# A change to a kernel

A Trainium2 kernel in raw Bass. Each change is traced through the code before it is run; then its result is given, and at the end why.

## The inputs

From the reference program:

~~~python
D_MODEL = 1024
BATCH = 1
SEQ = 2048
DEPTH = 2
DEC_BATCH = 8
DEC_SEQ = 4
PAST_LEN = 4096
PAGE_SIZE = 128
HEAD_DIM = 128
H_A = 4
H_B = 4
H_C = 4
H_D = 4
W_A = H_A * HEAD_DIM
W_B = H_B * HEAD_DIM
W_C = H_C * HEAD_DIM
W_D = H_D * HEAD_DIM
CONV_W = 4
CHUNK = 64
Q_BLOCK = 128
D_BRANCHES = ((128, 1), (512, 4), (2048, 16))
D_WIN_MAX = 2048
RET_DECAY_EXP0 = 5.0
ALIBI_MAX_BIAS = 8.0
FORGET_BIAS_INIT = 3.0
EPS = 1e-6
N_EVEN = (DEPTH + 1) // 2
N_ODD = DEPTH // 2
EVEN_SPLITS = (W_A, W_A, W_A, W_A, H_A, H_A, W_B, W_B, W_B, W_B)
ODD_SPLITS = (W_C, W_C, W_C, W_C, H_C, W_D, W_D, W_D, W_D)
EVEN_IN = 4 * W_A + 2 * H_A + 4 * W_B
ODD_IN = 4 * W_C + H_C + 4 * W_D
kernel_name = 'hybrid_deltanet_retention_fox_dilated_step'
F32 = jnp.float32
~~~

The reference program's inputs, by name, type and shape:

~~~text
x_prompt: float32 [1, 2048, 1024]
x_sample: float32 [8, 4, 1024]
cache_fox_k: float32 [320, 1, 128, 4, 128]
cache_fox_v: float32 [320, 1, 128, 4, 128]
cache_fox_logf: float32 [320, 1, 128, 4]
page_table: int32 [8, 32]
cache_win_k: float32 [1, 8, 2048, 4, 128]
cache_win_v: float32 [1, 8, 2048, 4, 128]
state_delta: float32 [1, 8, 4, 128, 128]
state_delta_conv: float32 [1, 8, 3, 1536]
state_ret: float32 [1, 8, 4, 128, 128]
norm_even: float32 [1, 1024]
w_in_even: float32 [1, 1024, 4104]
conv_w: float32 [1, 4, 1536]
a_log: float32 [1, 4]
dt_bias: float32 [1, 4]
a_norm: float32 [1, 128]
b_norm: float32 [1, 512]
w_out_even: float32 [1, 1024, 1024]
norm_odd: float32 [1, 1024]
w_in_odd: float32 [1, 1024, 4100]
c_q_norm: float32 [1, 128]
c_k_norm: float32 [1, 128]
f_bias: float32 [1, 4]
d_q_norm: float32 [1, 128]
d_k_norm: float32 [1, 128]
w_out_odd: float32 [1, 1024, 1024]
~~~

## The kernel

This version passes the check below. Parts that the changes do not touch are left out, as marked.

~~~python
from contextlib import ExitStack
import numpy as np
import concourse.bass as bass
from concourse import mybir
from concourse.alu_op_type import AluOpType as ALU
F32 = mybir.dt.float32
I32 = mybir.dt.int32
ACT = mybir.ActivationFunctionType
X = mybir.AxisListType.X
P = 128
D_MODEL = 1024
KT = D_MODEL // P
T = 2048
TILES = T // P
B = 8
L = 4
TS = B * L
NT = T + TS
CH = 416
NC = NT // CH
H = 4
HD = H * P
G = 4
PAGE = 128
NPG = 32
NPHYS = 320
WBUF = 2048
WT = 7
# ... lines 29 to 34 left out
def shape_constants():
    i = np.arange(P)
    f = np.float32
    lower = i[:, None] > i[None, :]
    c = {
        "ident": np.eye(P), "ones": np.ones((P, P)),
        "not_lower": np.where(lower, 0, BIG), "not_causal": np.where(lower, BIG, 0),
# ... lines 42 to 44 left out
        c[f"under{2 * s}"] = (i[:, None] // (2 * s) == i[None, :] // (2 * s)) & (i[:, None] // s > i[None, :] // s)
    c["causal_bias"] = np.where(i[None, :] > i[:, None], -BIG, 0)
    c["later"] = lower
    s = np.arange(TS)
    same = s[:, None] // L == s[None, :] // L
    pad = lambda a: np.pad(a, ((0, P - a.shape[0]), (0, 0)))
    c["s_not_lower"] = pad(np.where(same & (s[:, None] > s[None, :]), 0, BIG))
    c["s_not_causal"] = pad(np.where(same & (s[:, None] <= s[None, :]), 0, BIG))
    c["s_last"] = pad(same & (s[None, :] % L == L - 1))
    c["s_prefix"] = pad(same & (s[:, None] <= s[None, :]))
# ... lines 55 to 62 stand in the diff
        n = ((d >= 0) & (d <= 128)).astype(int) + ((d >= 0) & (d <= 512) & (d % 4 == 0)) \
            + ((d >= 0) & (d <= 2048) & (d % 16 == 0))
        return n
    def bias(d, h):
        n = reach(d)
        return np.where(n > 0, np.log(np.maximum(n, 1)) - slope[h] * d, -BIG)
    new = np.stack([np.where(same, bias(s[None, :] - s[:, None], h), -BIG) for h in range(H)], 1)
    c["s_window"] = np.pad(new.reshape(TS, H * TS), ((0, P - TS), (0, 0)))
    rows = window_rows().reshape(WT, P)
    past = np.zeros((P, WT, H, L))
    for h in range(H):
        for q in range(L):
            past[:, :, h, q] = bias(WBUF + q - rows, h).T
    c["window_past"] = past.reshape(P, -1)
    names, cols, at = {}, [], 0
    for k, v in c.items():
        v = np.asarray(v, f)
# ... lines 80 to 82 left out
    pack = np.concatenate(cols, 1)
    m = np.arange(T)
    window = np.stack([bias(i[:, None] + (T - P) - m[None, :], h) for h in range(H)]).astype(f)
    lg = np.log1p(-np.exp2(-5.0 - np.arange(H, dtype=np.float64)))
    ret = np.zeros((H, P, RET), f)
    for h in range(H):
        d = i[None, :] - i[:, None]
        ret[h, :, 0:P] = np.where(d >= 0, np.exp(np.maximum(d, 0) * lg[h]) * SCALE, 0)
        ret[h, :, P:2 * P] = np.exp((i + 1.0) * lg[h])[None, :]
        ret[h, :, 256] = np.exp((P - 1.0 - i) * lg[h]) * SCALE
        ret[h, :, 257] = np.exp(P * lg[h])
        ds = s[None, :] - s[:, None]
        ret[h, :TS, 258:290] = np.where(same & (ds >= 0), np.exp(np.maximum(ds, 0) * lg[h]) * SCALE, 0)
        ret[h, :, 290:322] = np.exp((s % L + 1.0) * lg[h])[None, :]
        ret[h, :TS, 322] = np.exp((L - 1.0 - s % L) * lg[h]) * SCALE
        ret[h, :, 323] = np.exp(L * lg[h])
    reset = np.ones((1, NT), f)
    reset[0, 0:T:P] = 0
    reset[0, T::L] = 0
    return {"c_pack": pack, "c_window": window, "c_ret": ret, "c_reset": reset}, names
RET = 324
def window_rows():
    g = np.arange(96)[:, None] * 16 + np.arange(4)[None, :]
    return np.concatenate([g.reshape(-1), np.arange(1536, 2048)])
# ... lines 107 to 135 left out
def load_tokens(nc, k, io):
    with ExitStack() as c:
# ... lines 138 to 144 left out
        conv_rows = c.enter_context(nc.sbuf_tensor("conv_rows", [28, 3 * HD], F32))
# ... lines 146 to 170 left out
        def _(pe):
            pe.wait_ge(const_loaded, 16)
            pe.wait_ge(rows_loaded, 32)
            for j in range(12):
                last = pe.transpose(k.ps[2][:, j * 28:(j + 1) * 28], conv_rows[:, j * P:(j + 1) * P], k.c("ident")[0:28, 0:28])
            last.then_inc(rows_turned, 1)
            for t in range(TILES + 1):
                n = P if t < TILES else TS
                pe.wait_ge(x_loaded[t % SLOTS], 16 * (t // SLOTS + 1))
                for half, copied in ((0, left_copied), (1, right_copied)):
                    if t >= 1:
                        pe.wait_ge(copied, t)
                    for j in range(4):
                        kk = 4 * half + j
                        last = pe.transpose(k.ps[half][:, j * P:j * P + n], xrow[0:n, t % SLOTS, kk * P:(kk + 1) * P],
                                            k.c("ident")[0:n, 0:n])
# ... lines 187 to 197 left out
        def _(act):
            for t in range(TILES + 1):
                n = P if t < TILES else TS
                act.wait_ge(x_turned, 2 * t + 2)
                act.copy(k.xT[:, 4:8, t * P:t * P + n],
# ... lines 203 to 247 left out
def row_gates_even(nc, k, io):
    with ExitStack() as c:
# ... lines 250 to 255 left out
        rows = c.enter_context(nc.sbuf_tensor("rows", [36, NT], F32))
# ... lines 257 to 262 left out
        def _(sp):
# ... lines 264 to 269 left out
            sp.dma_start(io.scr_g, rows[HI, :]).then_inc(stored, 16)
            sp.wait_ge(stored, 16)
        @block.vector
        def _(dve):
# ... lines 274 to 276 left out
            for n in range(NC):
                dve.wait_ge(row_ready, n + 1)
                dve.tensor_tensor(rows[:, n * CH:(n + 1) * CH], k.ps[n % 2][0:36, 0:CH], k.rstd[0:36, n * CH:(n + 1) * CH],
                                  ALU.mult).then_inc(row_taken, 1)
            dve.wait_ge(a_step, 1)
            dve.tensor_scalar(rows[0:4, :], tmp[0:4, :], 0.5, 0.5, ALU.mult, ALU.add).then_inc(d_step, 1)
            dve.tensor_scalar(tmp2[HI, :], rows[HI, :], k.small[HI, 1:2], 0.0, ALU.add, ALU.max).then_inc(d_step, 1)
# ... lines 284 to 291 left out
            dve.tensor_tensor_scan(rows[HI, :], reset[HI, :], tmp2[HI, :], 0.0, ALU.mult, ALU.add).then_inc(d_step, 1)
# ... lines 293 to 300 left out
        def _(act):
            act.wait_ge(row_taken, NC)
            act.activation(tmp[0:4, :], rows[0:4, :], ACT.Tanh, scale=0.5).then_inc(a_step, 1)
            act.activation(tmp[HI, :], rows[HI, :], ACT.Abs, bias=k.small[HI, 1:2]).then_inc(a_step, 1)
# ... lines 305 to 310 left out
        def _(pe):
# ... lines 312 to 320 left out
            for half in range(2):
                pe.matmul(k.ps[2 + half][:, 0:324], k.c("ones"), k.zero[:, 0:324], start=True, stop=True)
                for t in range(9 * half, 17 if half else 9):
                    m = P if t < TILES else TS
                    a = 36 * (t - 9 * half)
                    last = pe.transpose(k.ps[2 + half][0:m, a:a + 36], rows[:, t * P:t * P + m], k.c("ident")[0:36, 0:36])
                last.then_inc(turned, 1)
    clear(nc, [w_loaded, w_zero, w_scaled, row_ready, row_taken, a_step, d_step, turned, cols_ready, stored])
def head_weights(k, io, branch, col, w_loaded, w_scaled):
# ... lines 330 to 333 left out
    def sync(sp):
        for m in range(4):
            sp.dma_start(k.w[:, :, m * P:(m + 1) * P], wv[:, :, bass.ds(col + offs[m], P)]).then_inc(w_loaded, 16)
# ... lines 337 to 341 left out
def project_head(nc, k, io, c, branch, h, dst):
    sem = lambda n: c.enter_context(nc.semaphore(f"{n}_{branch}"))
    w_loaded, w_scaled, proj_ready, proj_taken = sem("w_loaded"), sem("w_scaled"), sem("proj_ready"), sem("proj_taken")
    if branch in NEXT:
        col = (h + 1) * P + (h + 1) // H * (NEXT[branch] - HD)
# ... lines 347 to 357 left out
    def vector(dve, at):
        m, n = divmod(at, NC)
        dve.wait_ge(proj_ready, at + 1)
        for out, a, b in dst(m, n):
            r = k.rstd[:, n * CH + a:n * CH + b]
            src = k.ps[at % 2][:, a:b]
            if len(out.shape) == 3:
                r = r.rearrange("p (x y) -> p x y", y=L)
                src = src.rearrange("p (x y) -> p x y", y=L)
# ... lines 367 to 373 left out
        last = pe.matmul(k.ps[SUMS + n][:, 0:CH], k.c("ones"), src[:, n * CH:(n + 1) * CH], start=True, stop=True)
# ... lines 375 to 379 left out
class Order:
    def __init__(self, eng, sem):
        self.eng, self.sem, self.n = eng, sem, 0
    def after(self, ins):
        ins.then_inc(self.sem, 1)
        self.n += 1
        self.eng.wait_ge(self.sem, self.n)
def head_A(nc, k, io, h):
    with ExitStack() as c:
        sbuf = lambda n, s: c.enter_context(nc.sbuf_tensor(n, s, F32))[:]
        sem = lambda n: c.enter_context(nc.semaphore(n))
        raw = sbuf("raw", [P, 3, 3 + T + B * 7])
# ... lines 392 to 428 left out
        def _(sp):
            sp.dma_start(g_row, io.scr_g[bass.ds(h, 1), :].broadcast_to([P, NT])).then_inc(s["g_loaded"], 16)
# ... lines 431 to 437 left out
            sp.dma_start(S0, io.state_delta[0, :, bass.ds(h, 1), :, :].rearrange("b o k v -> k (b o) v")).then_inc(s["s_loaded"], 16)
# ... lines 439 to 441 left out
            sp.dma_start(io.out_delta_prompt[0, 0, bass.ds(h, 1)].rearrange("o k v -> (o k) v"), S[:, TILES % 2, :]).then_inc(s["out_stored"], 16)
            sp.wait_ge(s["sn_kept"], 1)
            sp.dma_start(io.out_delta_sample[0, :, bass.ds(h, 1), :, :].rearrange("b o k v -> k (b o) v"), S0).then_inc(s["out_stored"], 16)
            for i in range(2):
                sp.wait_ge(s["post_ready"], i + 1)
                sp.dma_start(io.scr_o[bass.ds(h, 1)].rearrange("o p n -> (o p) n")[:, parts[i]], O[:, parts[i]]).then_inc(s["out_stored"], 16)
# ... lines 448 to 452 left out
        def _(pe):
            def turn_conv(m):
# ... lines 455 to 457 left out
                pe.transpose(k.ps[7][0:27, 0:P], convo, k.c("ident")).then_inc(s["conv_turned"], 1)
# ... lines 459 to 595 left out
        def _(dve):
# ... lines 597 to 667 left out
            for gi, (t0, ng, w) in enumerate(groups):
# ... lines 669 to 695 left out
                def others():
                    kt = lambda ap: v3(ap, P)
# ... lines 698 to 726 left out
                take([cp(NTr, SUM), lambda h2, half: dve.tensor_tensor(part(X0, half), made(SUM, h2, half), hmask("ident", half), ALU.add)])
# ... lines 728 to 770 left out
        def _(act):
            for b in (h, h + H):
                for dst, src in ((io.out_win_k_sample, io.cache_win_k), (io.out_win_v_sample, io.cache_win_v)):
                    act.dma_start(dst[0, bass.ds(b, 1), 0:WBUF - L].rearrange("b (g r) h d -> (b g) (r h d)", g=28),
                                  src[0, bass.ds(b, 1), L:WBUF].rearrange("b (g r) h d -> (b g) (r h d)", g=28)).then_inc(k.windows_shifted, 16)
# ... lines 776 to 809 left out
            def keep_u(tile):
                act.wait_ge(s["u_made"], tile + 1)
                act.copy(u, u_bank).then_inc(s["u_kept"], 1)
            def keep_o(tile):
                act.wait_ge(s["o_made"], tile + 1)
                act.copy(O[:, tile * P:(tile + 1) * P], o_bank).then_inc(s["o_kept"], 1)
# ... lines 816 to 859 left out
            act.copy(u[0:TS, :], k.ps[0][0:TS, 0:P]).then_inc(s["u_kept"], 1)
            act.wait_ge(s["o_made"], TILES + 1)
            act.copy(O[:, T:NT], k.ps[1][:, 0:TS]).then_inc(s["o_kept"], 1)
# ... lines 863 to 868 left out
def head_B(nc, k, io, h):
    with ExitStack() as c:
        sbuf = lambda n, s: c.enter_context(nc.sbuf_tensor(n, s, F32))[:]
# ... lines 872 to 894 left out
        def _(sp):
            sp.dma_start(ret, io.c_ret[bass.ds(h, 1)].rearrange("o p n -> (o p) n")).then_inc(s["ret_loaded"], 16)
            sp.dma_start(R0, io.state_ret[0, :, bass.ds(h, 1), :, :].rearrange("b o k v -> k (b o) v")).then_inc(s["r0_loaded"], 16)
# ... lines 898 to 900 left out
            sp.dma_start(io.out_ret_prompt[0, 0, bass.ds(h, 1)].rearrange("o k v -> (o k) v"), R[:, TILES % 2, :]).then_inc(s["stored_b"], 16)
            sp.wait_ge(s["rn_kept"], 1)
            sp.dma_start(io.out_ret_sample[0, :, bass.ds(h, 1), :, :].rearrange("b o k v -> k (b o) v"), R0).then_inc(s["stored_b"], 16)
            for i in range(2):
                sp.wait_ge(s["post_b"], i + 1)
                sp.dma_start(io.scr_o[bass.ds(h + H, 1)].rearrange("o p n -> (o p) n")[:, parts[i]], O[:, parts[i]]).then_inc(s["stored_b"], 16)
# ... lines 907 to 1043 left out
        def _(act):
# ... lines 1045 to 1054 left out
            for tile in range(TILES + 1):
                n = P if tile < TILES else TS
                act.wait_ge(s["o_made"], tile + 1)
                act.copy(O[:, tile * P:tile * P + n], k.ps[6 + tile % 2][:, 0:n]).then_inc(s["o_kept_b"], 1)
# ... lines 1059 to 1164 left out
def row_gates_odd(nc, k, io):
    with ExitStack() as c:
# ... lines 1167 to 1172 left out
        rows = c.enter_context(nc.sbuf_tensor("frows", [4, NT], F32))
# ... lines 1174 to 1186 left out
        def _(dve):
# ... lines 1188 to 1190 left out
            for n in range(NC):
                dve.wait_ge(row_ready, n + 1)
                dve.tensor_tensor(rows[:, n * CH:(n + 1) * CH], k.ps[n % 2][0:4, 0:CH], k.rstd[0:4, n * CH:(n + 1) * CH],
                                  ALU.mult).then_inc(row_taken, 1)
            dve.wait_ge(a_step, 3)
            dve.tensor_scalar(rows[:, :], rows[:, :], k.small[0:4, 2:3], 0.0, ALU.add, ALU.min).then_inc(d_step, 1)
            dve.wait_ge(d_step, 1)
            dve.tensor_tensor(rows[:, :], rows[:, :], tmp[:, :], ALU.subtract).then_inc(d_step, 1)
            dve.wait_ge(d_step, 2)
            dve.tensor_tensor_scan(tmp[:, 0:T], one[:, :], rows[:, 0:T], 0.0, ALU.mult, ALU.add).then_inc(d_step, 1)
# ... lines 1201 to 1205 left out
        def _(act):
            act.wait_ge(row_taken, NC)
            act.activation(tmp[:, :], rows[:, :], ACT.Abs, bias=k.small[0:4, 2:3]).then_inc(a_step, 1)
# ... lines 1209 to 1213 left out
        def _(pe):
# ... lines 1215 to 1224 left out
            for t in range(TILES + 1):
                m = P if t < TILES else TS
                last = pe.transpose(k.ps[2][0:m, 4 * t:4 * t + 4], rows[:, t * P:t * P + m], k.c("ident")[0:4, 0:4])
            last.then_inc(turned, 1)
    clear(nc, [w_loaded, w_scaled, row_ready, row_taken, a_step, d_step, turned, cols_ready, stored])
def head_attention(nc, k, io, h, branch):
    with ExitStack() as c:
        sbuf = lambda n, s: c.enter_context(nc.sbuf_tensor(f"{n}{branch}", s, F32))[:]
        sem = lambda n: c.enter_context(nc.semaphore(f"{n}_{branch}"))
        fox = branch == "C"
        ktok, vtok = sbuf("ktok", [P, TILES + 1, P]), sbuf("vtok", [P, TILES + 1, P])
        bias = sbuf("bias", [P, T])
        sc = sbuf("sc", [P, 2, T])
        wt = sbuf("wt", [P, 2, G * P])
        otok = sbuf("otok", [P, 2, P])
        qgain = sbuf("qgain", [P, 1])
        cmax, stat = sbuf("cmax", [P, 3, G]), sbuf("stat", [P, 3, 3])
        sq = sc[:, 0:2, :].rearrange("p a n -> p (a n)")[:, 0:NT]
# ... lines 1243 to 1245 left out
        slots = [sc[:, 0, :], sc[:, 1, :], Q[:, 2, 0:T]]
        keep = k.foxs if fox else k.wins
        gq, gk = (k.vec[:, 1:2], k.vec[:, 2:3]) if fox else (k.vec[:, 3:4], k.vec[:, 4:5])
        w_sems, p_sync, p_pool, p_tensor, p_vector = project_head(
            nc, k, io, c, branch, h, lambda m, n: [(Q[:, m, n * CH:(n + 1) * CH], 0, CH)])
        names = ["bias_loaded", "sq_done", "ss_done", "ln_done", "root_done", "normed", "gate_done", "kv_turned", "kv_kept",
                 "scores_made", "scores_kept", "max_ready", "exp_done", "wt_made", "wt_kept_v", "wt_kept_s", "o_made",
# ... lines 1253 to 1255 left out
        kout, vout, ks, vs = ((io.out_fox_k_prompt[0, 0], io.out_fox_v_prompt[0, 0],
                               io.out_fox_k_sample.rearrange("b o l h d -> (b o l) h d"), io.out_fox_v_sample.rearrange("b o l h d -> (b o l) h d"))
                              if fox else (io.out_win_k_prompt[0, 0], io.out_win_v_prompt[0, 0], None, None))
# ... lines 1259 to 1265 left out
        def _(sp):
            src = io.scr_f[bass.ds(h, 1), :].broadcast_to([P, T]) if fox else io.c_window[bass.ds(h, 1)].rearrange("o p n -> (o p) n")
# ... lines 1268 to 1272 left out
            for dst, ap in ((kout, ktok), (vout, vtok)):
                sp.dma_start(dst[:, bass.ds(h, 1), :].rearrange("(t p) o d -> p t (o d)", p=P), ap[:, 0:TILES, :]).then_inc(s["stored"], 16)
            if fox:
                for dst, ap in ((ks, ktok), (vs, vtok)):
                    sp.dma_start(dst[:, bass.ds(h, 1), :].rearrange("t o d -> t (o d)"), ap[0:TS, TILES, :]).then_inc(s["stored"], 16)
            else:
                for dst, ap in ((io.out_win_k_sample, ktok), (io.out_win_v_sample, vtok)):
                    for b in range(B):
                        sp.dma_start(dst[0, b, WBUF - L:WBUF, bass.ds(h, 1), :].rearrange("l o d -> l (o d)"), ap[b * L:(b + 1) * L, TILES, :]).then_inc(s["stored"], 16)
            for a, b in ((0, TILES - 2), (TILES - 2, TILES)):
                sp.wait_ge(s["o_done"], b)
                sp.dma_start(io.scr_o[bass.ds(h + (0 if fox else H), 1)].rearrange("o p n -> (o p) n")[:, a * P:b * P],
                             O[:, a * P:b * P]).then_inc(s["stored"], 16)
            sp.wait_ge(s["stored"], 16 * (2 + (2 if fox else 2 * B) + 2))
# ... lines 1287 to 1290 left out
        def _(pe):
            def turn_kv(g):
# ... lines 1293 to 1296 left out
                for which in range(2):
# ... lines 1298 to 1300 left out
                    for t in ts:
                        w = P if t < TILES else TS
                        last = pe.transpose(k.ps[5 + which][0:w, (t % 4) * P:(t % 4 + 1) * P], Q[:, 1 + which, t * P:t * P + w], k.c("ident"))
# ... lines 1304 to 1316 left out
            def scores(i, ch):
# ... lines 1318 to 1320 left out
                diag = fox and ch == n_chunks[i] - 1
                last = pe.matmul(k.ps[ch][:, 0:n], Q[:, 0, i * P:(i + 1) * P], Q[:, 1, j * P:j * P + n], start=True, stop=not diag)
                if diag:
                    last = pe.matmul(k.ps[ch][:, n - P:n], k.c("ident"), k.c("causal_bias"), start=False, stop=True)
                last.then_inc(s["scores_made"], 1)
            def turn(i, ch):
# ... lines 1327 to 1331 left out
                for jj in range(in_chunk(i, ch)):
                    j = G * ch + jj
                    last = pe.transpose(k.ps[4 + at % 2][:, jj * P:(jj + 1) * P], slots[i % 3][:, j * P:(j + 1) * P], k.c("ident"))
                last.then_inc(s["wt_made"], 1)
            def weigh(i, ch):
                name, count = kept_by(i, ch)
                pe.wait_ge(s[name], count)
                if ch == 0 and i >= 2:
                    pe.wait_ge(s["otok_ready"], i - 1)
                for jj in range(in_chunk(i, ch)):
                    j = G * ch + jj
                    last = pe.matmul(k.ps[6 + i % 2][:, 0:P], wt[:, (first[i] + ch) % 2, jj * P:(jj + 1) * P], vtok[:, j, :],
                                     start=(j == 0), stop=(j == i))
                if ch == n_chunks[i] - 1:
                    last.then_inc(s["o_made"], 1)
            def turn_output(i):
# ... lines 1348 to 1350 left out
                pe.transpose(k.ps[6 + i % 2][:, P:2 * P], otok[:, i % 2, :], k.c("ident")).then_inc(s["o_turned"], 1)
            for i in range(2):
                scores(i, 0)
            for i in range(TILES):
                for step in range(steps(i)):
                    if i + 2 < TILES and step < n_chunks[i + 2]:
                        scores(i + 2, step)
                    if step == 0:
                        pe.wait_ge(s["exp_done"], i + 1)
                    if step < n_chunks[i]:
                        turn(i, step)
                    if 1 <= step <= n_chunks[i]:
                        weigh(i, step - 1)
# ... lines 1364 to 1367 left out
        def _(dve):
# ... lines 1369 to 1387 left out
            for which, src in ((0, Q[:, 0, T:NT]), (1, Q[:, 1, T:NT]), (2, Q[:, 3, T:NT])):
                dve.tensor_copy(keep[:, which, bass.ds(h, 1), :].rearrange("p o t -> p (o t)"), src)
            dve.tensor_copy((k.foxv if fox else k.winv)[:, bass.ds(h, 1), :].rearrange("t o d -> t (o d)"), vtok[0:TS, TILES, :])
            dve.wait_ge(s["bias_loaded"], 16)
            def soften(i, ch):
# ... lines 1393 to 1396 left out
                at = j * P + (0 if fox else T - (i + 1) * P)
                dve.tensor_tensor_reduce(slots[i % 3][:, j * P:j * P + n], k.ps[ch][:, 0:n], bias[:, at:at + n], 1.0, -3e38,
                                         ALU.add, ALU.max, cmax[:, i % 3, ch:ch + 1]).then_inc(s["scores_kept"], 1)
            def maximum(i):
                dve.wait_ge(s["scores_kept"], first[i] + n_chunks[i])
                d.after(dve.tensor_reduce(stat[:, i % 3, 0:1], cmax[:, i % 3, 0:n_chunks[i]], X, ALU.max))
# ... lines 1403 to 1406 left out
            for i in range(TILES + 1):
                for step in range(steps(i) if i < TILES else 3):
# ... lines 1409 to 1415 left out
                    if step == 0 and i:
                        dve.wait_ge(s["exp_done"], i)
# ... lines 1418 to 1429 left out
        def _(act):
# ... lines 1431 to 1439 left out
            def soft(i):
                n = (i + 1) * P
                act.wait_ge(s["max_ready"], i + 1)
                act.activation(slots[i % 3][:, 0:n], slots[i % 3][:, 0:n], ACT.Exp, bias=stat[:, i % 3, 0:1],
                               accum_out=stat[:, i % 3, 1:2]).then_inc(s["exp_done"], 1)
            soft(0)
            for i in range(TILES):
                if i + 1 < TILES:
                    soft(i + 1)
                for ch in range(2, n_chunks[i]):
# ... lines 1450 to 1452 left out
                    act.copy(wt[:, at % 2, 0:n], k.ps[4 + at % 2][:, 0:n]).then_inc(s["wt_kept_s"], 1)
    clear(nc, w_sems + list(s.values()))
def sample_new_scores(nc, k, io):
    with ExitStack() as c:
# ... lines 1457 to 1461 left out
        def _(pe):
            pe.matmul(k.ps[0][0:TS, 0:H], k.c("s_prefix")[0:TS, :], k.logf_cols[0:TS, TILES, :], start=True, stop=True).then_inc(prefix, 1)
            for f, keep in enumerate((k.foxs, k.wins)):
                for hh in range(H):
                    last = pe.matmul(k.ps[1 + f][0:TS, hh * TS:(hh + 1) * TS], keep[:, 1, hh, :], keep[:, 0, hh, :], start=True, stop=True)
                last.then_inc(dot, 1)
        @block.vector
        def _(dve):
            dve.memset(k.sc_all[:, :, :], -BIG)
            dve.memset(k.qpad[:, :, :, :], 0.0)
# ... lines 1472 to 1482 left out
def page_of(k, eng, b, p):
    return eng.value_load(k.pages[0:1, bass.ds(b * NPG + p, 1)], min_val=0, max_val=NPHYS - 1)
def load_first_keys(k, io, sp, b, loaded):
    for p in range(RING):
        page = page_of(k, sp, b, p)
        sp.dma_start(k.kring[:, p, :], io.cache_fox_k[bass.ds(page, 1)].rearrange("n o t h d -> (n o t) (h d)")).then_inc(loaded, 16)
# ... lines 1489 to 1493 left out
            def _(sp):
                load_first_keys(k, io, sp, 0, loaded)
        clear(nc, [loaded])
def sample_attention(nc, k, io, b):
    with ExitStack() as c:
        sbuf = lambda n, s: c.enter_context(nc.sbuf_tensor(n, s, F32))[:]
        sem = lambda n: c.enter_context(nc.semaphore(n))
        ITEMS = NPG + WT
        GR = 4 * H
# ... lines 1503 to 1509 stand in the diff
        lfp = sbuf("lfp", [NPG, PAGE * H])
        lft, pre, later, fbias = [sbuf(n, [P, H * NPG]) for n in ("lft", "pre", "later", "fbias")]
        mx, sm, mrow, mdiag, rs = sbuf("mx", [P, 2, GR]), sbuf("sm", [P, 2, GR]), sbuf("mrow", [GR, 2]), sbuf("mdiag", [GR, 2, GR]), sbuf("rs", [P, 2, GR])
        ov, res = srow, sbuf("res", [P, 2, GR])
        k_loaded = [sem(f"k_loaded{i}") for i in range(RING)]
        VG = 8
# ... lines 1516 to 1522 stand in the diff
        sc = k.sc_all
        kf, vf = io.cache_fox_k.rearrange("n o t h d -> n t (o h d)"), io.cache_fox_v.rearrange("n o t h d -> n t (o h d)")
        lf = io.cache_fox_logf.rearrange("n o t h -> n (o t h)")
        kw, vw = (a[0].rearrange("b r h d -> b r (h d)") for a in (io.cache_win_k, io.cache_win_v))
        by_act = lambda p: p % 2 == 1 or p >= 36
# ... lines 1528 to 1534 stand in the diff
                return src[bass.ds(b, 1), 512 * i:512 * (i + 1), :].rearrange("o (g r) c -> (o g) r c", r=16)[:, 0:4, :]
            return src[bass.ds(b, 1), 1536 + P * (i - 3):1536 + P * (i - 2), :].rearrange("o r c -> (o r) c")
        @block.sync
        def _(sp):
            for p in range(ITEMS):
                if p >= RING:
                    sp.wait_ge(s["k_turned"], p - RING + 1)
                if p < NPG:
                    page = page_of(k, sp, b, p)
                    if p >= RING:
                        sp.dma_start(kring[:, p % RING, :], kf[bass.ds(page, 1)].rearrange("o t c -> (o t) c")).then_inc(k_loaded[p % RING], 16)
                    if p % 2 == 0:
                        sp.dma_start(lfp[p:p + 1, :], lf[bass.ds(page, 1), :]).then_inc(s["lf_loaded"], 16)
                else:
                    sp.dma_start(kring[:, p % RING, :], window_tile(kw, p - NPG)).then_inc(k_loaded[p % RING], 16)
# ... lines 1550 to 1552 left out
        def _(pe):
            def turn_keys(p):
# ... lines 1555 to 1559 left out
                for hh in range(H):
                    last = pe.transpose(k.ps[p % 2][:, hh * P:(hh + 1) * P], kring[:, p % RING, hh * P:(hh + 1) * P], k.c("ident"))
                last.then_inc(s["k_turned"], 1)
            def score(g):
                for p in range(G * g, G * g + in_group(g)):
                    name, count = kept_by(p)
                    pe.wait_ge(s[name], count)
                if g == 0:
                    pe.wait_ge(s["q_ready"], 1)
                if g >= 2:
# ... lines 1570 to 1584 stand in the diff
                pe.transpose(small[f][0:GR, 0:P], mx[:, f, :], k.c("ident")).then_inc(s["max_turned"], 1)
            def spread_maxima(f):
                pe.wait_ge(s["max_diag"], f + 1)
                pe.matmul(small[f][:, P:P + GR], k.c("ones")[0:GR, :], mdiag[:, f, :], start=True, stop=True).then_inc(s["max_made"], 1)
            def output(f):
# ... lines 1590 to 1599 stand in the diff
                    score(p // G - 1)
                if p % G == 3 and p > G:
                    turn_scores(p // G - 1)
                if p == NPG + 2:
                    pe.wait_ge(s["lf_loaded"], 16 * NPG // 2)
                    pe.wait_ge(s["lf_loaded_s"], 16 * NPG // 2)
                    for hh in range(H):
                        last = pe.transpose(k.ps[6][:, hh * NPG:(hh + 1) * NPG], lfp.rearrange("p (t h) -> p h t", h=H)[:, hh, :], k.c("ident")[0:NPG, 0:NPG])
                    last.then_inc(s["lf_turned"], 1)
                if p == NPG + 4:
                    pe.wait_ge(s["later_ready"], 1)
                    pe.matmul(k.ps[7][:, 0:P], k.c("later"), lft, start=True, stop=False)
                    pe.matmul(k.ps[7][:, 0:P], k.c("ones"), later, start=False, stop=True).then_inc(s["fbias_made"], 1)
            score(GROUPS - 1)
            turn_scores(GROUPS - 2)
            turn_maxima(0)
            turn_scores(GROUPS - 1)
            spread_maxima(0)
            pe.wait_ge(s["exp_done"], 1)
# ... lines 1619 to 1635 stand in the diff
            g = p // G
            eng.wait_ge(s["k_turned"], p + 1)
            if g >= 2 and p % G < 2:
                eng.wait_ge(s["rows_made"], g - 1)
            copy(kt[:, g % 2, :, (p % G) * P:(p % G + 1) * P], k.ps[p % 2].rearrange("p (h t) -> p h t", h=H)).then_inc(s[kept], 1)
        @block.vector
        def _(dve):
# ... lines 1643 to 1655 stand in the diff
            p3 = pre.rearrange("p (h n) -> p h n", h=H)
            dve.tensor_tensor(later.rearrange("p (h n) -> p h n", h=H), repeat(p3[:, :, NPG - 1], 2, NPG), p3, ALU.subtract).then_inc(s["later_ready"], 1)
            dve.wait_ge(s["fbias_made"], 1)
            d.after(dve.tensor_copy(fbias, k.ps[7][:, 0:P]))
            def maxima(f):
                dve.tensor_reduce(mx[:, f, :], sc[:, parts[f], :].rearrange("p n g -> p g n"), X, ALU.max).then_inc(s["max_cols"], 1)
            def shift(f):
                dve.wait_ge(s["max_turned"], f + 1)
                d.after(dve.tensor_reduce(mrow[:, f:f + 1], small[f][0:GR, 0:P], X, ALU.max))
                dve.tensor_scalar(mdiag[:, f, :], k.c("ident")[0:GR, 0:GR], mrow[:, f:f + 1], None, ALU.mult).then_inc(s["max_diag"], 1)
                dve.wait_ge(s["max_made"], f + 1)
                n = parts[f].stop - parts[f].start
                dve.tensor_tensor(pr[:, parts[f], :], sc[:, parts[f], :], repeat(small[f][:, P:P + GR], 1, n), ALU.subtract).then_inc(s["shifted"], 1)
# ... lines 1669 to 1681 stand in the diff
            sums(0)
# ... lines 1683 to 1694 stand in the diff
        def _(act):
            def take_scores(g):
                act.wait_ge(s["rows_made"], g + 1)
# ... lines 1698 to 1704 stand in the diff
                    act.dma_start(vslot[p], vf[bass.ds(page, 1)].rearrange("o t c -> (o t) c")).then_inc(v_loaded[p // VG], 16)
                    if p % 2:
                        act.dma_start(lfp[p:p + 1, :], lf[bass.ds(page, 1), :]).then_inc(s["lf_loaded_s"], 16)
                else:
                    act.dma_start(vwin[:, p - NPG, :], window_tile(vw, p - NPG)).then_inc(s["vw_loaded"], 16)
            for p in range(ITEMS):
                if by_act(p):
                    take_keys(act, act.copy, p, "kt_kept_s")
                if p >= 2:
# ... lines 1714 to 1718 left out
            take_scores(GROUPS - 1)
            for f in range(2):
                act.wait_ge(s["shifted"], f + 1)
                act.activation(pr[:, parts[f], :], pr[:, parts[f], :], ACT.Exp).then_inc(s["exp_done"], 1)
# ... lines 1723 to 1731 left out
def write_tokens(nc, k, io):
    with ExitStack() as c:
# ... lines 1734 to 1739 left out
        def _(pe):
            for t in range(TILES + 1):
                n = P if t < TILES else TS
                for half, taken in ((0, left), (1, right)):
                    if t >= 2:
                        pe.wait_ge(taken, t - 1)
                    for j in range(4):
                        last = pe.transpose(k.ps[half + 2 * (t % 2)][0:n, j * P:(j + 1) * P], k.xT[:, 4 * half + j, t * P:t * P + n], k.c("ident"))
# ... lines 1748 to 1757 left out
        def _(act):
            for t in range(TILES + 1):
# ... lines 1760 to 1763 left out
                act.copy(row[0:n, t % SLOTS, 512:1024], k.ps[1 + 2 * (t % 2)][0:n, :]).then_inc(right, 1)
# ... lines 1765 to 1774 left out
def build(nc, io, const_names, stop=99):
    with ExitStack() as c:
        sb = lambda n, s, dt=F32: c.enter_context(nc.sbuf_tensor(n, s, dt))[:]
        k = Chip()
        width = io.c_pack.shape[1]
        k.xT, k.rstd = sb("xT", [P, KT, NT]), sb("rstd", [P, NT])
        k.pack = sb("pack", [P, width])
        k.c = lambda n: k.pack[:, const_names[n][0]:const_names[n][0] + const_names[n][1]]
        k.big = sb("big", [P, 4 * NT + KT * 4 * P + NT])
# ... lines 1784 to 1786 left out
        k.conv_cols, k.cw_head = sb("conv_cols", [P, 12, 28]), sb("cw_head", [P, 3, 4])
        k.gate_cols, k.logf_cols = sb("gate_cols", [P, 2, H, TILES + 1]), sb("logf_cols", [P, TILES + 1, H])
        k.g_even, k.g_odd, k.b_norm = sb("g_even", [P, KT]), sb("g_odd", [P, KT]), sb("b_norm", [P, H])
        k.vec, k.small, k.pages = sb("vec", [P, 5]), sb("small", [36, 4]), sb("pages", [1, B * NPG], I32)
        k.eps, k.one, k.zero = sb("eps", [P, 1]), sb("one", [P, 1]), sb("zero", [P, 324])
        k.ps4 = c.enter_context(nc.psum_tensor("ps0123", [P, 4 * 512], F32))[:]
        k.ps = [k.ps4[:, i * 512:(i + 1) * 512] for i in range(4)]
        k.ps += [c.enter_context(nc.psum_tensor(f"ps{i}", [P, 512], F32))[:] for i in range(4, 8)]
        with nc.semaphore("windows_shifted") as windows_shifted:
# ... lines 1796 to 1813 left out
            if stop > 3:
                output_projection(nc, k, io, 0)
                row_gates_odd(nc, k, io)
                k.foxs, k.wins = sb("foxs", [P, 3, H, TS]), sb("wins", [P, 3, H, TS])
                k.foxv, k.winv = sb("foxv", [TS, H, P]), sb("winv", [TS, H, P])
                k.snew, k.osample = sb("snew", [TS, 2, H, TS]), sb("osample", [P, 2 * H, TS])
            if stop > 4:
                with nc.Fori(0, H) as h:
                    head_attention(nc, k, io, h, "C")
            if stop > 5:
# ... lines 1824 to 1830 stand in the diff
                first_keys(nc, k, io)
                with nc.Fori(0, B) as b:
                    sample_attention(nc, k, io, b)
                store_sample_heads(nc, k, io)
                output_projection(nc, k, io, 1)
            if stop > 3:
                write_tokens(nc, k, io)
            with nc.Block() as block:
                @block.sync
# ... lines 1840 to 1844 left out
_OUTS = [("y_prompt", (1, T, D_MODEL)), ("y_sample", (B, L, D_MODEL)),
         ("fox_k_prompt", (1, 1, T, H, P)), ("fox_v_prompt", (1, 1, T, H, P)), ("fox_logf_prompt", (1, 1, T, H)),
         ("fox_k_sample", (B, 1, L, H, P)), ("fox_v_sample", (B, 1, L, H, P)), ("fox_logf_sample", (B, 1, L, H)),
         ("win_k_prompt", (1, 1, T, H, P)), ("win_v_prompt", (1, 1, T, H, P)),
         ("win_k_sample", (1, B, WBUF, H, P)), ("win_v_sample", (1, B, WBUF, H, P)),
         ("delta_prompt", (1, 1, H, P, P)), ("delta_conv_prompt", (1, 1, 3, 3 * HD)),
         ("delta_sample", (1, B, H, P, P)), ("delta_conv_sample", (1, B, 3, 3 * HD)),
# ... lines 1852 to 1906 left out
def declare(nc, inputs):
    tensors, arrays = {}, {}
    consts, names = shape_constants()
    given = {n: np.ascontiguousarray(inputs[n]) for n in _INS}
# ... lines 1911 to 1928 left out
~~~

## The check

Each version is built for the chip and then run in the instruction-level simulator with its race detector on. The run must end, and the outputs must be finite and agree with the reference within bounds. A version can fail by a data race, a semaphore race, a deadlock, NaN or inf, wrong values, a read of memory that it has not written, or a refusal by the build. The simulator fills memory that was never written with NaN and refuses most reads of bytes that still belong to an earlier tile.

## Change 1, to the kernel above

~~~diff
--- before.py
+++ after.py
@@ -55,8 +55,6 @@
     c["s_bias"] = pad(np.where(same & (s[:, None] <= s[None, :]), 0, -BIG))
     c["s_cols"] = np.broadcast_to((s[None, :] // L == np.arange(B)[:, None]).reshape(1, -1), (P, B * TS))
     c["s_rows"] = pad(s[:, None] // L == np.arange(B)[None, :])
-    r = np.arange(4 * H)
-    c["head_cols"] = pad((r[:, None] // L == np.arange(HD)[None, :] // P))
     c["page_reset"] = np.broadcast_to((np.arange(H * NPG) % NPG != 0)[None, :], (P, H * NPG))
     slope = 2.0 ** (-8.0 * np.arange(1, H + 1) / H)
     def reach(d):
@@ -1503,7 +1501,7 @@
         GROUPS = -(-ITEMS // G)
         FOX_GROUPS = NPG // G
         kring, kt = k.kring, sbuf("kt", [P, 2, H, G * P])
-        srow = sbuf("srow", [GR, 2, G * P])
+        srow = sbuf("srow", [P, 2, G * P])
         vwin = sbuf("vwin", [P, WT, HD])
         vslot = [k.big[:, i * HD:(i + 1) * HD] for i in range(28)] + [k.rstd[:, i * HD:(i + 1) * HD] for i in range(4)]
         pr = sbuf("pr", [P, NPG + 1 + WT + 1, GR])
@@ -1516,7 +1514,7 @@
         v_loaded = [sem(f"v_loaded{i}") for i in range(NPG // VG)]
         names = ["vw_loaded", "lf_loaded", "lf_loaded_s", "k_turned", "kt_kept_v", "kt_kept_s", "rows_made", "rows_kept",
                  "scores_turned", "q_ready", "lf_turned", "later_ready", "fbias_made", "max_cols", "max_turned",
-                 "max_diag", "max_made", "shifted", "exp_done", "sums_ready", "sums_made", "pv_made", "ov_ready", "ot_made",
+                 "max_diag", "max_made", "shifted", "exp_done", "sums_ready", "sums_made", "pv_made", "ov_ready", "ot_made", "scores_taken",
                  "next_keys", "order"]
         s = {n: sem(n) for n in names}
         block = c.enter_context(nc.Block())
@@ -1528,7 +1526,6 @@
         kept_by = lambda p: ("kt_kept_s" if by_act(p) else "kt_kept_v", sum(by_act(x) == by_act(p) for x in range(p + 1)))
         in_group = lambda g: min(G, ITEMS - G * g)
         parts = (slice(0, NPG + 1), slice(NPG + 1, NPG + 2 + WT))
-        scores_at = (k.ps[4], k.ps[5][:, 0:WT * GR])
         small = (k.ps[6], k.ps[7])
         def window_tile(src, i):
             if i < 3:
@@ -1570,15 +1567,15 @@
                     pe.wait_ge(s["rows_kept"], g - 1)
                 n = in_group(g) * P
                 for hh in range(H):
-                    last = pe.matmul(k.ps[2 + g % 2][0:GR, 0:n], k.qpad[:, int(g >= FOX_GROUPS), hh, :], kt[:, g % 2, hh, 0:n],
-                                     start=(hh == 0), stop=(hh == H - 1))
+                    last = pe.matmul(k.ps[2 + g % 2][32 * hh:32 * hh + 32, 0:n], k.qpad[:, int(g >= FOX_GROUPS), hh, :], kt[:, g % 2, hh, 0:n],
+                                     start=True, stop=True)
                 last.then_inc(s["rows_made"], 1)
             def turn_scores(g):
                 pe.wait_ge(s["rows_kept"], g + 1)
-                f = int(g >= FOX_GROUPS)
+                if g >= 2:
+                    pe.wait_ge(s["scores_taken"], g - 1)
                 for i in range(in_group(g)):
-                    at = GR * (G * g + i - NPG * f)
-                    last = pe.transpose(scores_at[f][:, at:at + GR], srow[:, g % 2, i * P:(i + 1) * P], k.c("ident")[0:GR, 0:GR])
+                    last = pe.transpose(k.ps[4 + g % 2][:, i * P:(i + 1) * P], srow[:, g % 2, i * P:(i + 1) * P], k.c("ident"))
                 last.then_inc(s["scores_turned"], 1)
             def turn_maxima(f):
                 pe.wait_ge(s["max_cols"], f + 1)
@@ -1590,10 +1587,12 @@
                 pe.wait_ge(s["sums_ready"], f + 1)
                 pe.matmul(k.ps[2 + f][:, 0:GR], k.c("ones"), sm[:, f, :], start=True, stop=True).then_inc(s["sums_made"], 1)
                 pe.wait_ge(s["ov_ready"], f + 1)
+                pe.transpose(k.ps[4 + f][:, 0:P], ov[:, f, 0:P], k.c("ident")).then_inc(s["ot_made"], 1)
+            def weigh(bank, weights, rows, start, stop):
                 for hh in range(H):
-                    last = pe.matmul(k.ps[4 + f][:, 0:GR], ov[:, f, hh * P:(hh + 1) * P], k.c("ident")[0:GR, 0:GR],
-                                     start=(hh == 0), stop=(hh == H - 1))
-                last.then_inc(s["ot_made"], 1)
+                    last = pe.matmul(bank[32 * hh:32 * hh + L, 0:P], weights[:, L * hh:L * hh + L], rows[:, hh * P:(hh + 1) * P],
+                                     start=start, stop=stop)
+                return last
             for p in range(ITEMS):
                 turn_keys(p)
                 if p % G == 1 and p > G:
@@ -1619,17 +1618,17 @@
             for p in range(NPG):
                 if p % VG == 0:
                     pe.wait_ge(v_loaded[p // VG], 16 * VG)
-                pe.matmul(k.ps[0][0:GR, :], pr[:, p, :], vslot[p], start=(p == 0), stop=False)
+                weigh(k.ps[0], pr[:, p, :], vslot[p], p == 0, False)
                 if p == 6:
                     turn_maxima(1)
                 if p == 12:
                     spread_maxima(1)
-            pe.matmul(k.ps[0][0:GR, :], pr[0:TS, NPG, :], k.foxv.rearrange("t h d -> t (h d)"), start=False, stop=True).then_inc(s["pv_made"], 1)
+            weigh(k.ps[0], pr[0:TS, NPG, :], k.foxv.rearrange("t h d -> t (h d)"), False, True).then_inc(s["pv_made"], 1)
             pe.wait_ge(s["exp_done"], 2)
             pe.wait_ge(s["vw_loaded"], 16 * WT)
             for i in range(WT):
-                pe.matmul(k.ps[1][0:GR, :], pr[:, NPG + 1 + i, :], vwin[:, i, :], start=(i == 0), stop=False)
-            pe.matmul(k.ps[1][0:GR, :], pr[0:TS, NPG + 1 + WT, :], k.winv.rearrange("t h d -> t (h d)"), start=False, stop=True).then_inc(s["pv_made"], 1)
+                weigh(k.ps[1], pr[:, NPG + 1 + i, :], vwin[:, i, :], i == 0, False)
+            weigh(k.ps[1], pr[0:TS, NPG + 1 + WT, :], k.winv.rearrange("t h d -> t (h d)"), False, True).then_inc(s["pv_made"], 1)
             output(0)
             output(1)
         def take_keys(eng, copy, p, kept):
@@ -1643,13 +1642,22 @@
             d = Order(dve, s["order"])
             for f, keep in enumerate((k.foxs, k.wins)):
                 for hh in range(H):
-                    last = dve.tensor_copy(k.qpad[:, f, hh, L * hh:L * hh + L], keep[:, 0, hh, bass.ds(b * L, L)])
+                    last = dve.tensor_copy(k.qpad[:, f, hh, 0:L], keep[:, 0, hh, bass.ds(b * L, L)])
             last.then_inc(s["q_ready"], 1)
             for f, blk in ((0, NPG), (1, NPG + 1 + WT)):
                 dve.tensor_copy(sc[0:TS, blk, :].rearrange("p (h q) -> p h q", h=H), k.snew[:, f, :, bass.ds(b * L, L)])
+            def take_columns(g):
+                f = int(g >= FOX_GROUPS)
+                n, at = in_group(g), G * g + f
+                dve.wait_ge(s["scores_turned"], g + 1)
+                dve.tensor_copy(sc[:, at:at + n, :].rearrange("p n (h q) -> p n h q", h=H),
+                                k.ps[4 + g % 2][:, 0:n * P].rearrange("p (n h c) -> p n h c", n=n, h=H)[:, :, :, 0:L]).then_inc(s["scores_taken"], 1)
             for p in range(ITEMS):
                 if not by_act(p):
                     take_keys(dve, dve.tensor_copy, p, "kt_kept_v")
+                if p % G == 0 and p >= 2 * G:
+                    take_columns(p // G - 2)
+            take_columns(GROUPS - 2)
             dve.wait_ge(s["lf_turned"], 1)
             d.after(dve.tensor_copy(lft, k.ps[6][:, 0:P]))
             d.after(dve.tensor_tensor_scan(pre, k.c("page_reset"), lft, 0.0, ALU.mult, ALU.add))
@@ -1669,13 +1677,15 @@
             def sums(f):
                 dve.wait_ge(s["exp_done"], f + 1)
                 dve.tensor_reduce(sm[:, f, :], pr[:, parts[f], :].rearrange("p n g -> p g n"), X, ALU.add).then_inc(s["sums_ready"], 1)
-            dve.wait_ge(s["scores_turned"], FOX_GROUPS)
-            d.after(dve.tensor_tensor(sc[:, 0:NPG, :].rearrange("p n (h q) -> p n h q", h=H), scores_at[0].rearrange("p (n h q) -> p n h q", n=NPG, h=H),
+            dve.wait_ge(s["scores_taken"], FOX_GROUPS)
+            fox = sc[:, 0:NPG, :].rearrange("p n (h q) -> p n h q", h=H)
+            d.after(dve.tensor_tensor(fox, fox,
                                       repeat(fbias.rearrange("p (h n) -> p n h", h=H), 3, L), ALU.add))
             maxima(0)
             shift(0)
-            dve.wait_ge(s["scores_turned"], GROUPS)
-            d.after(dve.tensor_tensor(sc[:, NPG + 1:NPG + 1 + WT, :], scores_at[1].rearrange("p (n g) -> p n g", n=WT),
+            take_columns(GROUPS - 1)
+            dve.wait_ge(s["scores_taken"], GROUPS)
+            d.after(dve.tensor_tensor(sc[:, NPG + 1:NPG + 1 + WT, :], sc[:, NPG + 1:NPG + 1 + WT, :],
                                       k.c("window_past").rearrange("p (n g) -> p n g", n=WT), ALU.add))
             maxima(1)
             shift(1)
@@ -1683,12 +1693,14 @@
             sums(1)
             for f in range(2):
                 dve.wait_ge(s["pv_made"], f + 1)
-                dve.tensor_tensor(ov[:, f, :], k.ps[f][0:GR, :], k.c("head_cols")[0:GR, :], ALU.mult).then_inc(s["ov_ready"], 1)
+                dve.tensor_copy(ov[:, f, 0:P], k.ps[f][:, 0:P]).then_inc(s["ov_ready"], 1)
             for f, keep in enumerate((k.foxs, k.wins)):
                 dve.wait_ge(s["sums_made"], f + 1)
                 d.after(dve.reciprocal(rs[:, f, :], k.ps[2 + f][:, 0:GR]))
                 dve.wait_ge(s["ot_made"], f + 1)
-                d.after(dve.tensor_tensor(res[:, f, :], k.ps[4 + f][:, 0:GR], rs[:, f, :], ALU.mult))
+                d.after(dve.tensor_tensor(res[:, f, :].rearrange("p (h q) -> p h q", h=H),
+                                          k.ps[4 + f][:, 0:P].rearrange("p (h c) -> p h c", h=H)[:, :, 0:L],
+                                          rs[:, f, :].rearrange("p (h q) -> p h q", h=H), ALU.mult))
                 dve.tensor_tensor(k.osample[:, f * H:(f + 1) * H, bass.ds(b * L, L)], res[:, f, :].rearrange("p (h q) -> p h q", h=H),
                                   keep[:, 2, :, bass.ds(b * L, L)], ALU.mult)
         @block.scalar
@@ -1698,7 +1710,7 @@
                 if g >= 2:
                     act.wait_ge(s["scores_turned"], g - 1)
                 n = in_group(g) * P
-                act.copy(srow[:, g % 2, 0:n], k.ps[2 + g % 2][0:GR, 0:n]).then_inc(s["rows_kept"], 1)
+                act.copy(srow[:, g % 2, 0:n], k.ps[2 + g % 2][:, 0:n]).then_inc(s["rows_kept"], 1)
             def values(p):
                 if p < NPG:
                     page = page_of(k, act, b, p)
@@ -1824,7 +1836,7 @@
                 with nc.Fori(0, H) as h:
                     head_attention(nc, k, io, h, "D")
             if stop > 6:
-                k.qpad = sb("qpad", [P, 2, H, 4 * H])
+                k.qpad = sb("qpad", [P, 2, H, 32])
                 k.sc_all = sb("sc_all", [P, NPG + 1 + WT + 1, 4 * H])
                 k.kring = sb("kring", [P, RING, HD])
                 sample_new_scores(nc, k, io)
~~~

### Trace

1. Hunks in order.
 - `shape_constants`: removes `r` and `head_cols`.
 - `srow` goes from 16 to 128 partitions; `ov` is still an alias of it.
 - A semaphore `scores_taken` is added to the name list.
 - `scores_at` is removed.
 - `score`: one matmul per head into a 32-row quadrant of banks 2 and 3. `turn_scores`: full 128x128 transposes into banks 4 and 5 by `g % 2`, with a new wait on `scores_taken`.
 - `output` becomes one transpose into bank 4 or 5; a helper `weigh` is added.
 - The value products go through `weigh` into four quadrants of banks 0 and 1.
 - Vector: `qpad` is filled at columns 0:L; `take_columns` is added, called inside the key loop, once after it, and once later.
 - Vector: the bias additions work in place on `sc`.
 - Vector: `ov` becomes a copy, and `res` reads bank 4 or 5 with a stride.
 - `take_scores` copies 128 rows.
 - `qpad` becomes `[P, 2, H, 32]`.

2. Constants by hand: NPG = 32, WT = 7, so ITEMS = 39; G = 4, GROUPS = 10, FOX_GROUPS = 8, and `in_group(9)` = 3. `by_act(p)` is true for odd p and for p >= 36.

3. Removed names. `head_cols` and `scores_at` were used at the lines the diff deletes, and no printed line still names them. Space: `c_pack` loses 512 columns, which is 2048 bytes a partition; `qpad` grows from 512 to 1024 bytes a partition; `srow` keeps its row length. The total falls.

4. Score operands. `qpad[:, f, hh, :]` is 128x32, so the output has 32 rows, at partition 0, 32, 64 or 96. The Trainium skill's TensorE page admits those four column tile positions. Each matmul has `start=True`; does one head clear another's result? On the PSUM page the zero region is the bank times the quadrants written, and each head has its own quadrant. Columns 4:32 of `qpad` are zero from `dve.memset(k.qpad[:, :, :, :], 0.0)`, and 0:L is rewritten for each b. All 128 rows of bank 2 or 3 are therefore written before `take_scores` copies them.

5. Score columns. After the transpose, column 32*h + q of each 128-column block holds head h, query q. `take_columns` reads `(n h c)` with c = 32 and keeps 0:L. For g = 0, `at` = 0; for g = 7, `at` = 28; for g = 8, `at` = 33; for g = 9, `at` = 37 with n = 3, ending at 40. Blocks 32 and 40 hold the new tokens. The indices agree with `parts`.

6. Reuse of banks 4 and 5. `turn_scores(2)` waits for `scores_taken` >= 1, which is group 0, the last user of bank 4. `turn_scores(9)` waits for >= 8, which is group 7 in bank 5. The reuse is ordered. The remaining question is whether those counts can always arrive.

7. Tensor order, by hand. In `for p in range(ITEMS)`, `turn_scores(p // G - 1)` runs when `p % G == 3 and p > G`: p = 7, 11, 15, 19, 23, 27, 31, 35, giving groups 0 to 7. So `scores_turned` reaches 8 at p = 35. The next calls are after the loop: `score(GROUPS - 1)`, then `turn_scores(GROUPS - 2)`, which is group 8 and the ninth increment.
 Inside the loop, p = 34 (`NPG + 2`) emits the forget-gate transposes and `lf_turned`. At p = 36 (`NPG + 4`) stands `pe.wait_ge(s["later_ready"], 1)`. Hence the ninth `scores_turned` lies behind `later_ready` on the tensor queue.

8. Vector order, by hand. In the key loop `take_columns(p // G - 2)` runs when `p % G == 0 and p >= 2 * G`: p = 8 takes group 0, p = 12 takes group 1, p = 20 takes group 3, and p = 36 takes group 7. Group 7 needs `scores_turned` >= 8, which the tensor queue delivers at p = 35, before its wait at 36. In the other direction, `turn_scores(7)` at p = 35 needs `scores_taken` >= 6, which is group 5, taken at vector p = 28. That closes too.
 Could a vector wait hold back keys the tensor engine needs sooner? Vector p = 8 needs `turn_scores(0)` at tensor p = 7. That needs the rows of group 0, scored at p = 5 from keys 0 to 3. The tensor side can get there, since vector has already copied its keys below 8, and key 8's copy comes before the wait. The loop runs to its end.

9. After the vector loop comes `take_columns(GROUPS - 2)`, which is group 8. Its first instruction is `dve.wait_ge(s["scores_turned"], g + 1)`, so >= 9. Only after it do `dve.wait_ge(s["lf_turned"], 1)`, the copy of `lft`, the scan into `pre`, and the subtraction with `.then_inc(s["later_ready"], 1)` follow.
 Is there another source for either count? `later_ready` is incremented by that subtraction alone in the printed code, and `scores_turned` by `turn_scores` alone. So vector waits for the ninth `scores_turned`, which the tensor queue issues after passing `later_ready`, which vector issues after that same wait. Tensor stands at p = 36 with `scores_turned` = 8; vector stands before `lft`. Neither queue can pass its wait, and no schedule avoids it. The old code had no vector wait on `scores_turned` ahead of `later_ready`; its first was after `fbias_made`.

10. Does a left-out line change this? The omitted lines in the tensor part lie in the start of the block and of `turn_keys`. The tensor loop from `turn_keys(p)` to `turn_scores(GROUPS - 2)` and the vector stretch from the key loop to `later_ready` are both printed whole. The semaphores are created in this context, and counts of 8 and 0 at the stop follow from the printed calls.

11. Remaining places, briefly. `weigh` writes rows 32*hh to 32*hh+3, with `start` on p == 0 for each quadrant, so no head clears another's sum. The copy of `k.ps[f][:, 0:P]` also reads rows 4:32 of each quadrant; `turn_keys` wrote all 128 rows of banks 0 and 1 earlier, so they hold finite key data. These land in output columns that `[:, :, 0:L]` drops.
 `ov[:, f, 0:P]` overwrites `srow` after `pv_made`, which on the in-order tensor queue comes after the last `turn_scores`. The transposes in `output` into banks 4 and 5 wait on `ov_ready`, after every `take_columns`. No second fault shows here.

12. Weighing. The layout, bank and quadrant changes hold together. The cycle between `take_columns(8)` before `later_ready` and the tensor wait at p = 36 before `turn_scores(8)` is certain in the first trip of the sample loop, b = 0. Nothing found earlier in the kernel fails before it. The forecast is a hang: tensor waiting on `later_ready`, vector on `scores_turned`.

Verdict before the run: it deadlocks (chance of passing: 2 in 100).

### Result

The version deadlocked.

~~~text
DeadlockException: Deadlock detected!
simulate(): machine quiescent with 18 timeline(s) still parked — deadlock:
  Core 0: PE waits for DVE, DVE waits for PE.
  The program has branches, so an instruction said to be still to come may never run.
  Core 0: PE is stuck at I-8700 (Matmult, kernel.py:1610): later_ready (Sem152) is 0 and must be >= 1. DVE I-9047 (TensorTensor, kernel.py:1665) would add 1, but comes 3 instructions after I-9041, where DVE is stuck.
  Core 0: DVE is stuck at I-9041 (TensorCopy, kernel.py:1653): scores_turned (Sem155) is 8 and must be >= 9. PE I-8415 (Matmult, kernel.py:1578) adds 1 on each pass of its loop, and PE is stuck in that loop at I-8700; 9 more instructions woul
~~~

## Trying a fix

Step 9 found this cycle. PE at `pe.wait_ge(s["later_ready"], 1)` reads 0; DVE in `take_columns(GROUPS - 2)` sees `scores_turned` at 8, needing 9. Group 8 must be taken after `later_ready` is raised; beside group 9, the `scores_taken` wait for eight groups also precedes it.

~~~diff
--- before.py
+++ after.py
@@ -1658,5 +1658,4 @@
                 if p % G == 0 and p >= 2 * G:
                     take_columns(p // G - 2)
-            take_columns(GROUPS - 2)
             dve.wait_ge(s["lf_turned"], 1)
             d.after(dve.tensor_copy(lft, k.ps[6][:, 0:P]))
@@ -1684,4 +1683,5 @@
             maxima(0)
             shift(0)
+            take_columns(GROUPS - 2)
             take_columns(GROUPS - 1)
             dve.wait_ge(s["scores_taken"], GROUPS)
~~~

`later_ready` no longer depends on group 8. `turn_scores(8)` needs seven taken groups and `turn_scores(9)` eight, all from the key loop, so `spread_maxima(0)` can release `shift(0)`. Groups 8 and 9 then wait in banks 4 and 5, which `output` reuses only after both are taken. Counts still end at 10 and no space is added. The remaining risk is a second fault in the quadrant products or the strided reads, which the hang hid. Chance of passing: 87 in 100.

The patched version passed the check.

The run confirms that the cycle is gone and that no further failure shows in the simulator; the patched version was not run on a chip. The patch cures the fault and keeps every part of the change. It gives up nothing that could have run: the tensor queue issues the transposes of group 8 only after its wait on `later_ready` and the two products behind it, so group 8 could never be copied ahead of `later_ready`. The two hunks belong together, and neither was tested alone.

## Why change 1 failed

Each engine stops at its own unmet wait, and what its queue holds behind that wait does not run. The message shows this rule. Before the change, the first vector wait on `scores_turned` stood after `fbias_made`, so nothing ahead of `later_ready` depended on the last groups. The Trainium skill's page on debugging hangs names unsatisfiable semaphore waits as a cause of hangs, so a chip would hang too (not run).

The trace in hindsight. Both forecasts were right. Steps 7 and 9 decided the case and hold: the counts of step 7 place the ninth `turn_scores` behind the tensor wait, and step 9 closes the cycle. The result also settles that the key loop gets through, as step 8 argued, since vector stood at the wait for group 8. The failing run did not reach the output part of step 11; the patched version keeps those lines and passes. The message does not print the trip number, so b = 0 in step 12 rests on the code.

To carry over. When a change adds a consumer wait between existing handshakes of two engines, list the producer's increments before each of its own waits, and check that the new count is reached before the producer waits on something queued behind the new wait.
